# A change to a kernel

A Trainium2 kernel in raw Bass. Each change is traced through the code before it is run; then its result is given, and at the end why.

## The inputs

From the reference program:

~~~python
D_MODEL = 1024
BATCH = 1
SEQ = 1024
DEPTH = 2
MEM_LEN = 256
A_HEADS = 8
A_HEAD_DIM = 64
IDX_HEADS = 4
IDX_DIM = 64
TOPK_MAX = 256
B_HEADS = 4
B_QK_DIM = 64
B_V_DIM = 2 * B_QK_DIM
MIX_WIDTH = A_HEADS * A_HEAD_DIM + B_HEADS * B_V_DIM
MEM_HEADS = 4
MEM_HEAD_DIM = D_MODEL // MEM_HEADS
D_FF = 2816
CONV_WIDTH = 3
ROPE_THETA = 500000.0
ROPE_FRACTION = 4
Q_BLOCK = 128
EPS = 1e-6
SPLITS = (A_HEADS * A_HEAD_DIM, A_HEAD_DIM, A_HEAD_DIM,
          IDX_HEADS * IDX_DIM, IDX_DIM, IDX_HEADS,
          2 * B_HEADS * B_QK_DIM, 2 * B_HEADS * B_QK_DIM, B_HEADS * B_V_DIM)
IN_WIDTH = sum(SPLITS)
kernel_name = 'hybrid_dsa_diffattn_convglu_trunk'
_drawn_inputs = setup_inputs
def setup_inputs(seed: int = 0) -> dict:
    key = jax.random.key(seed)
    ks = jax.random.split(key, 24)
    f32 = jnp.float32
    def nrm(k, shape, scale):
        return jax.random.normal(k, shape, f32) * scale
    def gain(k, shape):
        return 1.0 + 0.02 * jax.random.normal(k, shape, f32)
    offset = jax.random.randint(ks[2], (BATCH, 1), 0, 1024, dtype=jnp.int32)
    positions = offset + jnp.arange(SEQ, dtype=jnp.int32)[None, :]
    return {
        'x': nrm(ks[0], (BATCH, SEQ, D_MODEL), 1.0),
        'mem': nrm(ks[1], (BATCH, MEM_LEN, D_MODEL), 1.0),
        'positions': positions,
        'mix_norm_g': gain(ks[3], (DEPTH, D_MODEL)),
        'w_in': nrm(ks[4], (DEPTH, D_MODEL, IN_WIDTH), D_MODEL ** -0.5),
        'lambda_q1': nrm(ks[5], (DEPTH, B_QK_DIM), 0.1),
        'lambda_k1': nrm(ks[6], (DEPTH, B_QK_DIM), 0.1),
        'lambda_q2': nrm(ks[7], (DEPTH, B_QK_DIM), 0.1),
        'lambda_k2': nrm(ks[8], (DEPTH, B_QK_DIM), 0.1),
        'diff_norm_g': gain(ks[9], (DEPTH, B_V_DIM)),
        'w_out': nrm(ks[10], (DEPTH, MIX_WIDTH, D_MODEL), MIX_WIDTH ** -0.5),
        'mem_attn_norm_g': gain(ks[11], (DEPTH, D_MODEL)),
        'mem_norm_g': gain(ks[12], (DEPTH, D_MODEL)),
        'w_q_mem': nrm(ks[13], (DEPTH, D_MODEL, D_MODEL), D_MODEL ** -0.5),
        'w_kv_mem': nrm(ks[14], (DEPTH, D_MODEL, 2 * D_MODEL), D_MODEL ** -0.5),
        'w_o_mem': nrm(ks[15], (DEPTH, D_MODEL, D_MODEL), D_MODEL ** -0.5),
        'ffn_norm_g': gain(ks[16], (DEPTH, D_MODEL)),
        'w_gate_up': nrm(ks[17], (DEPTH, D_MODEL, 2 * D_FF), D_MODEL ** -0.5),
        'conv_w': nrm(ks[18], (DEPTH, CONV_WIDTH, D_FF), CONV_WIDTH ** -0.5),
        'conv_b': nrm(ks[19], (DEPTH, D_FF), 0.02),
        'w_down': nrm(ks[20], (DEPTH, D_FF, D_MODEL), D_FF ** -0.5),
        'final_norm_g': gain(ks[21], (D_MODEL,)),
    }
def setup_inputs(seed=0):
    import zlib
    import numpy as np
    out = dict(_drawn_inputs(seed))
    spreads = {}
    factors = {'diff_norm_g': 3.555,
     'mem_attn_norm_g': 8.0,
     'mem_norm_g': 8.0,
     'ffn_norm_g': 3.036,
     'conv_b': 4.238,
     'final_norm_g': 2.742}
    for name, (base, spread) in spreads.items():
        noise = np.random.default_rng([zlib.crc32(name.encode()), seed]).standard_normal(out[name].shape)
        drawn = base * np.exp(spread * noise) if base else spread * noise
        out[name] = __import__('jax').numpy.asarray(drawn.astype(out[name].dtype))
    for name, factor in factors.items():
        out[name] = (out[name] * factor).astype(out[name].dtype)
    return out
~~~

## The kernel

This version passes the check below. Parts that the changes do not touch are left out, as marked.

~~~python
from contextlib import ExitStack
import math
import numpy as np
import concourse.bass as bass
from concourse import mybir
DEPTH, T, D, MEM, F = 2, 1024, 1024, 256, 2816
P = 128
KC = D // P
NB = T // P
HALF = 512
A_HEADS, DH, I_HEADS, B_HEADS = 8, 64, 4, 4
TOPK = 256
# ... lines 13 to 15 left out
NF = F // P
SEL = [qb for qb in range(NB) if (qb + 1) * P > TOPK]
SO = [P * qb * (qb + 1) // 2 for qb in range(NB)]
# ... lines 19 to 50 left out
UNITS = weight_units()
U = len(UNITS)
U_AT = {(k, i): n for n, (k, i, _, _) in enumerate(UNITS)}
# ... lines 54 to 63 stand in the diff
BLOCKS = sum((BLOCKS_AT[m] for m in range(7)), []) + sum(BLOCKS_THEN, [])
NBL = len(BLOCKS)
N_EARLY = sum(len(BLOCKS_AT[m]) for m in range(7))
def blocks_until(b):
# ... lines 68 to 74 stand in the diff
    kind, _, kc, _ = UNITS[n]
    return [range(0, kc // 2), range(kc // 2, kc)] if kind in ("out", "km", "vm") else [range(kc)]
def splits(n, part=-1):
    return sum(len(parts(i % U)) for i in range(n)) + range(len(parts(n % U)))[part] + 1
VECTOR_LOWS = [U_AT["km", 3], U_AT["km", 6]]
def lows(n, part=-1):
    before = sum(len(parts(i % U)) for i in range(n) if i % U not in VECTOR_LOWS)
    return before + range(len(parts(n % U)))[part] + 1
def lows_by_vector(n, part=-1):
    before = sum(len(parts(i % U)) for i in range(n) if i % U in VECTOR_LOWS)
    return before + range(len(parts(n % U)))[part] + 1
N_PROJ = U_AT["qa", 2] + 1
FIRST_ROW = {"ra": R_RA1, "iq": R_IQ, "va": R_VA, "kb": R_KB, "rb": R_RB1, "qb": R_QB, "qa": R_QA}
TILES = [n for n in range(N_PROJ) if UNITS[n][0] != "vb"]
# ... lines 89 to 99 left out
I_LAST = U_AT["kb", 2]
ROUNDS = {n: 2 for n in range(I_LAST + 2, N_PROJ)}
ROUNDS[section(U_AT["rb", 0])] = 1
for _n in (U_AT["rb", 1], U_AT["vb", (0, 0)], U_AT["vb", (0, 1)], U_AT["vb", (1, 1)]):
    ROUNDS[_n] = 3
# ... lines 105 to 111 stand in the diff
    steps = STEPS
    for u in range(len(steps) + 3):
# ... lines 114 to 122 left out
def layer_jobs():
    j = []
    for n in range(N_PROJ):
        kind, i, _, _ = UNITS[n]
# ... lines 127 to 134 left out
    for n in range(o, KV_LAST + 1):
        kind, i, _, _ = UNITS[n]
# ... lines 137 to 141 left out
    for kind, i in MEMORY:
# ... lines 143 to 182 left out
N_POOL = 3
FIRST_SEL = (B_HEADS - 1) * NB + 4
# ... lines 185 to 190 stand in the diff
    ALU, ACT, AX = mybir.AluOpType, mybir.ActivationFunctionType, mybir.AxisListType
    ctx = ExitStack()
    with ctx:
        base = (nc.sbuf_base + 63) // 64 * 64
        def at(name, shape, dt, off):
            return nc.alloc_sbuf_tensor_at(name, shape, dt, offset=base + off)
# ... lines 197 to 279 left out
        up = ab("up", [P, T])
# ... lines 281 to 310 left out
        above = cst("above", [P, sum(qb + 1 for qb in BY_ACT) * P], u8)
        nsel = len(SEL)
# ... lines 313 to 320 stand in the diff
        cnt, ties_ok = cst("cnt", [P, nsel]), cst("ties_ok", [P, nsel])
# ... lines 322 to 342 left out
        full = [sem(f"full{s}") for s in range(SETS)]
# ... lines 344 to 356 stand in the diff
        stack_dma = [sem(f"stack_dma{k}") for k in range(2)]
        v_dma = [sem(f"v_dma{k}") for k in range(2)]
        qa_last = sem("qa_last")
# ... lines 360 to 366 left out
        per_layer = {
            spill_dma: 16 * KC, mem_dma: 16, src_done: NR - 6, qhi_done: NR, qlo_done: NR, vb_read: 2,
            hi_out[0]: 8 * NR, hi_out[1]: 8 * NR, lo_out[0]: 8 * NR, lo_out[1]: 8 * NR,
            idx_done: len(SEL) * I_HEADS, exb_done: 2 * B_HEADS * NB, ab_ready: B_HEADS * NB, nba_ready: 8 * NB, exa_done: 8 * NB,
            pa_pool: 2 * N_POOL * NB, pa_dve: 2 * (4 - N_POOL) * NB, rca_ready: 8 * NB, root_done: 1, ms_done: 3, memn_done: 2, memh_done: 2, meml_done: 2, nbm_ready: 8, pm_ready: 8,
            gate_c: NF, conv_done: 2 * NF, silu_done: NF, scaled: NF - 1, ahi_done: NF, alo_done: NF, rsm_done: B_HEADS,
# ... lines 373 to 380 stand in the diff
        X_MIX, X_OUT, X_QM, X_FF = 0, KC, 2 * KC, 3 * KC
        now = {"layer": 0}
        def after(eng, s, n):
            v = now["layer"] * per_layer[s] + n
            if v > 0:
                eng.wait_ge(s, v)
# ... lines 387 to 390 left out
        def wait_full(eng, job, l=None):
            eng.wait_ge(full[J[name(job, l)] % SETS], J[name(job, l)] // SETS + 1)
        def wait_drained(eng, job, l=None):
            eng.wait_ge(drained[J[name(job, l)] % SETS], J[name(job, l)] // SETS + 1)
        def wait_unit(eng, g):
            l, n = divmod(g, U)
            kind, i, _, _ = UNITS[n]
            if kind in ("vb", "vm") and i[1] == 0:
                eng.wait_ge(vb_read if kind == "vb" else vm_read, per_layer[vb_read if kind == "vb" else vm_read] * l + i[0] + 1)
            else:
                wait_full(eng, ("VB", i[0], 1) if kind == "vb" else ("MV", i[0]) if kind == "vm" else ("unit", n), l)
        def wait_lows(eng, g, part=-1):
            if g % U in VECTOR_LOWS:
                eng.wait_ge(lo_by_vector, lows_by_vector(g, part))
            else:
# ... lines 406 to 417 stand in the diff
            else:
# ... lines 419 to 425 stand in the diff
            f, i = q // NPR + 1, q % NPR
            c = len(SUMS) * (f - 1) + SUMS.index(i)
            after(eng, gu_dma[f % 2], 32 * ((f + 1) // 2))
# ... lines 429 to 435 left out
        def quarters(f):
            gate, up_w = gu_raw[f % 2]
            return {"A11": up_w[:, 0:HALF], "A12": up_w[:, HALF:], "A21": gate[:, 0:HALF], "A22": gate[:, HALF:]}
        def weight_source(q):
# ... lines 440 to 446 stand in the diff
            if kind in ("X3", "X4", "X6"):
                return more[:, 2 * ("X3", "X4", "X6").index(kind) + k // 2, HALF * (k % 2):HALF * (k % 2 + 1)]
            a = 0 if kind in ("B11", "X7") else HALF
            return xs[:, k if kind in ("B11", "X1") else 4 + k, a:a + HALF]
        def h_quarter(k, half):
            return h_t[:, k, HALF * half:HALF * half + HALF]
# ... lines 453 to 463 left out
        def source(r):
            kind, i, _, _ = UNITS[TILES[r]]
            return turned[i] if kind in ("ra", "rb") else y[r % 2]
        def low_keys(b):
# ... lines 468 to 470 left out
        def high_keys(b):
# ... lines 472 to 484 left out
        def evacuate_ta(eng, job, v):
            _, qb, g, k = job
# ... lines 487 to 495 left out
        def _(sp):
# ... lines 497 to 652 left out
                    wait_spilled(section_tiles(U_AT["qb", 2]))
# ... lines 654 to 667 left out
        def _(pool):
            def split_lo(g):
# ... lines 670 to 681 left out
                for i, ks in enumerate(parts(g % U)):
                    pool.wait_ge(hi_done, splits(g, i))
                    w = slice(ks[0] * c, (ks[-1] + 1) * c)
                    nc.gpsimd.tensor_tensor(w_lo[s][:, w], raw[s][:, w], w_hi[s][:, w].bitcast(f32), ALU.subtract).then_inc(lo_done, 1)
# ... lines 686 to 699 stand in the diff
            def gate_up(f):
                after(pool, silu_done, f + 1)
# ... lines 702 to 704 left out
                else:
                    wait_drained(pool, ("unit", U_AT["up", 0]))
                nc.gpsimd.tensor_tensor(cv[:, f % 2, :], cv[:, f % 2, :], up[:, :], ALU.mult).then_inc(ga_done, 1)
            def normalise_probabilities():
                for v, (qb, g) in enumerate(a_units()):
                    n = (qb + 1) * P
                    for i in range(N_POOL):
                        after(pool, rca_ready, 4 * v + i + 1)
                        nc.gpsimd.tensor_scalar(p_a[:, g, i, 0:n], p_a[:, g, i, 0:n], rca[:, v % 2, i:i + 1], None, ALU.mult).then_inc(pa_pool, 1)
            split_lo(0)
            for l in range(DEPTH):
                now["layer"] = l
                for n in range(1, U + 1):
# ... lines 718 to 724 stand in the diff
                            gate_up(f)
                    if n not in VECTOR_LOWS:
# ... lines 727 to 734 left out
        def _(act):
# ... lines 736 to 786 left out
            def evacuate_t(h, qb):
# ... lines 788 to 790 left out
                if u > 3:
                    wait_full(act, ("V", *STEPS[u - 4]))
                A(pt_b[:, 0:qb + 1, c * P:(c + 1) * P], bank(job)[:, 0:(qb + 1) * P].rearrange("p (k q) -> p k q", q=P),
                  ACT.Copy).then_inc(drained_of(job), 1)
            def evacuate_v(h, qb):
# ... lines 796 to 798 left out
                if u > 3:
                    wait_drained(act, ("V", *STEPS[u - 4]))
                A(out_b[:, h, qb, :], src, ACT.Copy, scale=rcb[:, u, 0:1])
                A(sq_junk[:, u % 4, :], src, ACT.Square, scale=rcb[:, u, 0:1], accum_out=ssb[:, at_col:at_col + 1]).then_inc(drained_of(job), 1)
            rounds = [0]
# ... lines 804 to 817 stand in the diff
                act.wait_ge(cs_out, 16)
                for b, qb in reversed(list(enumerate(SEL))):
                    w = (qb + 1) * P
                    half = score[:, SO[qb]:SO[qb] + w].bitcast(u16).rearrange("p (n h) -> p n h", h=2)[:, :, 0]
                    A(low_keys(b), half, ACT.Identity, scale=low_scale[:, b:b + 1], bias=low_bias[:, b:b + 1]).then_inc(low_done, 1)
# ... lines 823 to 842 left out
            for l in range(DEPTH):
# ... lines 844 to 878 left out
                def values(p):
                    dst = (v_pair, vt)[p]
                    after(act, idx_done, len(SEL) * I_HEADS)
                    after(act, qlo_done, section_tiles(U_AT["rb", 1]))
                    for i in range(2):
                        job = ("VB", p, i)
                        wait_full(act, job)
                        for j in range(4):
                            tb = 4 * i + j
                            ins = A(dst[:, :, tb * P:(tb + 1) * P], bank(job)[:, 2 * P * j:2 * P * (j + 1)].rearrange("p (h d) -> p h d", d=P),
                                    ACT.Copy, scale=rcol[:, tb:tb + 1])
                        ins.then_inc(drained_of(job), 1)
# ... lines 891 to 930 left out
                for ev in a_events():
                    v = units.index((ev[1], ev[2])) if ev[0] in ("SA", "TA", "VA") else None
                    if ev[0] == "SA":
                        _, qb, g, i = ev
# ... lines 935 to 949 left out
                    elif ev[0] == "VA":
                        wait_full(act, ev)
                        _, qb, g = ev
# ... lines 953 to 966 left out
                for n in range(U_AT["out", 0], KV_LAST + 1):
                    if n > U_AT["out", 0]:
                        split_hi(n + 1)
                    kind, m, _, _ = UNITS[n]
                    if kind == "vm":
                        p, half = m
# ... lines 973 to 1012 left out
                for kind, i in MEMORY:
# ... lines 1014 to 1023 left out
                    elif kind == "TM":
                        if i >= 2:
                            wait_full(act, ("VM", i - 2, 1))
                        for b in range(2):
                            wait_full(act, ("TM", i, b))
                            A(ptm(i, b)[0], bank(("TM", i, b))[:, :], ACT.Copy).then_inc(pthi_done, 1)
# ... lines 1030 to 1033 left out
                def raw_parts(blocks):
                    for b in blocks:
# ... lines 1036 to 1038 left out
                        if kind == "X1":
                            after(act, up_read, k + 1)
                        kk, half = (4 + k, 1) if kind == "X3" else (k, 0)
                        A(block_at(2, b), h_quarter(kk, half), ACT.Copy,
                          scale=packs[:, l, G_FF + kk:G_FF + kk + 1]).then_inc(xraw_done, 1)
# ... lines 1044 to 1053 stand in the diff
                        else:
                            A(block_at(0, b), src, ACT.Copy, scale=packs[:, l, at:at + 1]).then_inc(xhi_done, 1)
                def product_hi(q):
# ... lines 1057 to 1063 left out
                    if q < 4:
                        wait_full(act, ("unit", U_AT["gate", 0] + q // 2))
# ... lines 1066 to 1080 left out
                for m in range(KC):
# ... lines 1082 to 1086 left out
                    wait_drained(act, ("unit", OM + m))
# ... lines 1088 to 1097 left out
                high_blocks(BLOCKS_THEN[0])
                product_hi(0)
# ... lines 1100 to 1108 stand in the diff
                        if i == 0:
                            wait_product(act, q)
                            if f > 1:
                                wait_drained(act, ("GU", f - 1))
                            A(kept[:, :], bank(("GU", f))[:, 0:HALF], ACT.Copy).then_inc(first_kept, 1)
# ... lines 1114 to 1116 left out
                        if f == 1 and i < len(BLOCKS_THEN[2]):
                            high_blocks(BLOCKS_THEN[2][i:i + 1])
                        if i == 5:
# ... lines 1120 to 1126 stand in the diff
                chunk_hi(2)
                chunk_hi(3)
                split_hi(DOWN + 1)
                gate_silu(NF - 1)
                for g, ng in enumerate(FG):
                    for m in range(KC):
# ... lines 1133 to 1142 left out
                        wait_drained(act, ("unit", U_AT["down", (g, m)]))
# ... lines 1144 to 1152 left out
        def _(dve):
# ... lines 1154 to 1156 left out
            def link(ins):
                step[0] += 1
                ins.then_inc(dve_step, 1)
                dve.wait_ge(dve_step, step[0])
                return step[0]
            def mark(ins):
                step[0] += 1
                ins.then_inc(dve_step, 1)
                return step[0]
# ... lines 1166 to 1207 left out
                    V.tensor_tensor(t_lo[slot][rows, :], bank(("unit", n))[rows, :], t_hi[slot][rows, :].bitcast(f32), ALU.subtract).then_inc(qlo_done, 1)
                    after(dve, qlo_done, r + 1)
                    dve.sem_inc(drained_of(("unit", n)), 1)
# ... lines 1211 to 1259 left out
            for l in range(DEPTH):
                now["layer"] = l
                pack = packs[:, l, :]
                dve.wait_ge(rstd_ready, 2 * l + 1)
                if l == 0:
                    dve.wait_ge(tab_step, TAB_STEPS + 2)
                else:
                    dve.wait_ge(cs_in, 16 * l)
                    dve.wait_ge(scaled, (NF - 1) * l)
                mark(V.tensor_tensor(cos_t[:, :], cs_raw[:, 0, :], rstd_in[:, :], ALU.mult))
                link(V.tensor_tensor(sin_t[:, :], cs_raw[:, 1, :], rstd_in[:, :], ALU.mult))
                def query_scales():
                    dve.wait_ge(rcol_ready, l + 1)
                    mark(V.tensor_scalar(qs[:, :], rcol[:, :], DH ** -0.5, None, ALU.mult))
                    mark(V.tensor_scalar(nqs[:, :], rcol[:, :], -DH ** -0.5, None, ALU.mult))
                def first_masks():
# ... lines 1276 to 1282 stand in the diff
                def offer():
                    dve.wait_ge(dve_step, at["probe"])
# ... lines 1285 to 1292 stand in the diff
                def count(b):
                    keys = (high_keys, low_keys)[bits[at["round"]][0]]
                    w = (BY_VEC[b] + 1) * P
                    if "count" in at:
                        dve.wait_ge(dve_step, at["count"][-2])
# ... lines 1298 to 1300 left out
                def next_probes():
                    half, bit = bits[at["round"]]
# ... lines 1303 to 1331 stand in the diff
                    for b in range(nv):
                        count(b)
# ... lines 1334 to 1338 left out
                def threshold():
                    dve.wait_ge(dve_step, at["probe"])
# ... lines 1341 to 1346 left out
                    dve.sem_inc(thr_done, 1)
# ... lines 1348 to 1357 left out
                def index_scores(blocks, c):
                    for qb in blocks:
                        n = (qb + 1) * P
                        s = score[:, SO[qb]:SO[qb] + n]
                        for h in range(I_HEADS):
# ... lines 1363 to 1369 left out
                            ins.then_inc(idx_done, 1)
# ... lines 1371 to 1376 left out
                for n in range(2, I_LAST + 2):
# ... lines 1378 to 1383 left out
                        wait_drained(dve, ("TVW",))
# ... lines 1385 to 1390 stand in the diff
                for n in range(I_LAST + 2, N_PROJ + 1):
                    prepare(n)
                    if n in ROUNDS:
# ... lines 1394 to 1467 left out
                for ev in a_events():
                    v = units.index((ev[1], ev[2])) if ev[0] in ("SA", "TA", "VA") else None
                    if ev[0] == "SA":
                        _, qb, g, i = ev
# ... lines 1472 to 1572 left out
                for kind, i in MEMORY:
# ... lines 1574 to 1585 left out
                    elif kind == "TM":
                        for b in range(2):
                            after(dve, pthi_done, 2 * i + b + 1)
                            hi, lo = ptm(i, b)
                            V.tensor_tensor(lo, bank(("TM", i, b))[:, :], hi.bitcast(f32), ALU.subtract).then_inc(drained_of(("TM", i, b)), 1)
                    else:
                        for d in range(2):
                            job = ("VM", i, d)
                            after(dve, xhi_done, 3 * KC + 2 * i + d + 1)
                            V.tensor_tensor(xs_lo[:, 2 * i + d, :], bank(job)[:, :], xs_hi[:, 2 * i + d, :].bitcast(f32),
                                            ALU.subtract).then_inc(drained_of(job), 1)
                        if i < 2:
                            mem_normalise(i + 2)
                def sum_blocks(blocks):
                    for b in blocks:
                        kind, k = b
                        if b not in SUM_FIRST:
                            continue
                        dst = block_at(2, b)
                        if b in RAW_FIRST:
                            after(dve, xraw_done, RAW_FIRST.index(b) + 1)
# ... lines 1607 to 1613 stand in the diff
                        kind, k = b
                        after(dve, xhi_done, 4 * KC + blocks_until(b))
                        hi, src = block_at(0, b).bitcast(f32), block_at(2, b)
                        at = {"X6": G_FF + k, "X7": G_FF + 4 + k}.get(kind)
                        if at is None:
                            ins = V.tensor_tensor(block_at(1, b), src, hi, ALU.subtract)
                        else:
                            ins = V.scalar_tensor_tensor(block_at(1, b), src, packs[:, l, at:at + 1], hi, ALU.mult, ALU.subtract)
                        ins.then_inc(xlo_done, 1)
                def product_sum(q):
                    if q % NPR not in SUMS or q >= NQ:
                        return
                    dst, (x0, x1, op) = wait_sum_operands(dve, q), sum_operands(q)
                    V.tensor_tensor(dst, x0, x1, op).then_inc(sum_done, 1)
                def product_lo(q):
                    if q >= NQ:
                        return
                    hi, lo = product_weights(q)
                    after(dve, phi_done, q + 1)
                    V.tensor_tensor(lo, weight_source(q), hi.bitcast(f32), ALU.subtract).then_inc(plo_done, 1)
# ... lines 1634 to 1645 left out
                for m in range(KC):
# ... lines 1647 to 1651 left out
                    if m < KC - 1:
                        if m < 4:
                            wait_drained(dve, ("unit", OM + m))
# ... lines 1655 to 1662 left out
                dve.wait_ge(rstd_ready, 2 * l + 2)
# ... lines 1664 to 1667 left out
                after(dve, gate_done, 1)
                dve.sem_inc(drained_of(job), 1)
# ... lines 1670 to 1679 stand in the diff
                V.tensor_tensor(up[:, :], bank(job)[:, :], rstd_f[:, :], ALU.mult).then_inc(drained_of(job), 1)
                a_half, b_half = slice(0, HALF), slice(HALF, T)
                for f in range(1, NF):
                    gu, guc = ("GU", f), ("GUc", f)
                    for i in range(NPR):
                        q = NPR * (f - 1) + i
                        wait_product(dve, q)
# ... lines 1687 to 1699 stand in the diff
                            g_ = gs[:, 2 + HALF:2 + T]
                            link(V.tensor_tensor(g_, bank(gu)[:, a_half], kept[:, :], ALU.add))
# ... lines 1702 to 1712 stand in the diff
                            chunk_lo(2)
                            chunk_lo(3)
                        if i == 6:
                            taps(f)
                for g, ng in enumerate(FG):
                    for m in range(KC):
# ... lines 1719 to 1726 left out
                        else:
                            wait_drained(dve, ("unit", U_AT["down", (g, m)]))
# ... lines 1729 to 1740 left out
        def _(pe):
            now["layer"] = 0
            M = nc.tensor.matmul
# ... lines 1744 to 1748 left out
            def project(n, hi=xs_hi, lo=xs_lo, cols=T, ready=None, chunk_read=None, chunks=None, order=None):
                _, _, kc, c = UNITS[n]
# ... lines 1751 to 1756 left out
                for at, k in enumerate(order):
# ... lines 1758 to 1761 left out
                    x_hi, x_lo = [chunk_at(part, chunks + k) for part in range(2)] if chunks is not None else (hi[:, k, :], lo[:, k, :])
# ... lines 1763 to 1770 left out
            def project_values(p, h):
# ... lines 1772 to 1776 left out
                for tb in range(NB):
                    dst, t = sets[tb // 4][:, (tb % 4) * c:(tb % 4 + 1) * c], slice(tb * P, (tb + 1) * P)
                    for k in range(kc):
                        kk, w = h * kc + k, slice(k * c, (k + 1) * c)
# ... lines 1781 to 1787 left out
            def project_memory_values(p, h):
# ... lines 1789 to 1792 left out
                for b in range(2):
                    to, t = dst[:, HALF * b:HALF * b + c], slice(b * P, (b + 1) * P)
                    for i, ks in enumerate(parts(n)):
                        wait_lows(pe, g, i)
                        for k in ks:
                            kk, w = h * kc + k, slice(k * c, (k + 1) * c)
# ... lines 1799 to 1833 left out
            for l in range(DEPTH):
# ... lines 1835 to 1841 left out
                for n in range(1, N_PROJ):
                    kind, i, _, _ = UNITS[n]
# ... lines 1844 to 1878 left out
                for ev in b_events()[:-B_LATE]:
                    dst = claim(ev)
                    if ev[0] == "S":
                        _, h, qb, c = ev
# ... lines 1883 to 1896 left out
                for ev in a_events():
# ... lines 1898 to 1900 left out
                    if ev[0] == "SA":
                        _, qb, g, i = ev
# ... lines 1903 to 1914 left out
                    elif ev[0] == "TA":
                        _, qb, g, k0 = ev
# ... lines 1917 to 1934 left out
                for n in range(U_AT["out", 0], KV_LAST + 1):
                    kind, m, _, _ = UNITS[n]
# ... lines 1937 to 1952 left out
                def mem_scores(h):
# ... lines 1954 to 1956 left out
                    for c in range(2):
                        job = ("SM", h, c)
                        dst = claim(job)
                        for i in range(4):
                            t, to = slice((4 * c + i) * P, (4 * c + i + 1) * P), dst[:, i * MEM:(i + 1) * MEM]
# ... lines 1962 to 1967 left out
                for kind, i in MEMORY:
# ... lines 1969 to 1982 left out
                    else:
# ... lines 1984 to 1986 left out
                        for d in range(2):
# ... lines 1988 to 1990 left out
                            for b in range(2):
                                wait_drained(pe, ("TM", i, b))
                                hi, lo = ptm(i, b)
# ... lines 1994 to 2005 left out
                for f in range(1, NF):
                    pair = claim(("GU", f))
                    for i, (kind, to) in enumerate(PRODUCTS):
                        q = NPR * (f - 1) + i
                        if to == "c":
                            dst = claim(("GUc", f))[:, 0:HALF]
# ... lines 2012 to 2026 stand in the diff
                for g, ng in enumerate(FG):
# ... lines 2028 to 2052 left out
    qa, ka, va, qi, ki, wi, qb, kb, vb = np.split(np.arange(IN_W), np.cumsum([512, 64, 64, 256, 64, 4, 512, 512]))
# ... lines 2054 to 2082 left out
~~~

## The check

Each version is built for the chip and then run in the instruction-level simulator with its race detector on. The run must end, and the outputs must be finite and agree with the reference within bounds. A version can fail by a data race, a semaphore race, a deadlock, NaN or inf, wrong values, a read of memory that it has not written, or a refusal by the build. The simulator fills memory that was never written with NaN and refuses most reads of bytes that still belong to an earlier tile.

## Change 1, to the kernel above

~~~diff
--- before.py
+++ after.py
@@ -54,10 +54,10 @@
 F0 = [sum(FG[:g]) for g in range(len(FG))]
 OM, DOWN = U_AT["om", 0], U_AT["down", (0, 0)]
 KV_LAST = U_AT["vm", (3, 1)]
-PRODUCTS = [("B22", "a"), ("B11", "b"), ("X1", "c"), ("X3", "a"), ("X4", "b"), ("X6", "a"), ("X7", "b")]
+PRODUCTS = [("B22", "a"), ("B11", "b"), ("X3", "a"), ("X4", "b"), ("X1", "c"), ("X6", "a"), ("X7", "b")]
 NPR = len(PRODUCTS)
 NQ = NPR * (NF - 1)
-SUMS = [0, 1, 2, 5, 6]
+SUMS = [0, 1, 4, 5, 6]
 BLOCKS_AT = {m: [("X6", m)] for m in range(4)}
 BLOCKS_AT.update({m: [("X4", m - 4), ("X3", m - 4)] for m in range(4, 7)})
 BLOCKS_THEN = [[("X4", 3), ("X3", 3)], [("X1", k) for k in range(4)], [("X7", k) for k in range(4)]]
@@ -68,7 +68,7 @@
     i = BLOCKS.index(b)
     return i + 1 + KC * (i >= N_EARLY)
 RAW_FIRST = [b for b in BLOCKS if b[0] in ("X1", "X3", "X4")]
-SUM_FIRST = [b for b in BLOCKS if b[0][0] == "X" and b[0] != "X7"]
+SUM_FIRST = [b for b in BLOCKS if b[0][0] == "X"]
 CHUNK_AT = [0, 1, 2, 3] + [8, 9, 10, 11, 4, 5, 6, 7] + [0, 1, 2, 3, 12] + [13, 8, 9, 10, 11]
 SPLIT_AT = {(g - 1, m + KC - FG[g]): F0[g] + m for g in range(1, len(FG)) for m in range(FG[g])}
 def parts(n):
@@ -105,7 +105,7 @@
 STEPS = [(h, NB - 1 - i if h % 2 else i) for h in range(B_HEADS) for i in range(NB)]
 STEP_AT = {step: u for u, step in enumerate(STEPS)}
 POOL_SPLITS = range(U_AT["qb", 0], N_PROJ + 1)
-B_STEPS = [u for u, (_, qb) in enumerate(STEPS) if qb < NB // 2][:33 - sum(ROUNDS.values())]
+B_STEPS = [u for u, (_, qb) in enumerate(STEPS) if qb < NB // 2][:32 - sum(ROUNDS.values())]
 B_LATE = 3
 def b_events():
     ev = []
@@ -185,6 +185,7 @@
 assert FIRST_SEL > B_STEPS[-1] + 1
 BY_VEC, BY_ACT = SEL[:3], SEL[3:]
 TAB_STEPS = 12
+REFUSED = 16384.0
 NORMS = 3
 def program(nc, x, mem, pos, cols, gfin, w_in, w_out, w_q, w_kv, w_o, w_gu, w_dn, ident_in, vecs_in, cmask_in, h_spill, qk_spill, v_spill, cs_spill, act_spill, out):
     f32, f32r, i32, i16, u16, u8, i8 = (mybir.dt.float32, mybir.dt.float32r, mybir.dt.int32, mybir.dt.int16, mybir.dt.uint16, mybir.dt.uint8, mybir.dt.int8)
@@ -313,8 +314,8 @@
         thr_i = cst("thr_i", [P, nsel], i32)
         nv = len(BY_VEC)
         search_at = TAB + 3 * KB
-        (probe, base_p, over, need, below, keys_n) = (
-            at(n, [P, nsel], f32, search_at + 32 * k) for k, n in enumerate(("probe", "base_p", "over", "need", "below", "keys_n")))
+        (probe, base_p, over, need, below, keys_n, refused, fewest) = (
+            at(n, [P, nsel], f32, search_at + 32 * k) for k, n in enumerate(("probe", "base_p", "over", "need", "below", "keys_n", "refused", "fewest")))
         (top, below_zero, low_scale, low_bias, low) = (
             at(n, [P, nsel], f32, search_at + 320 + 32 * k) for k, n in enumerate(("top", "below_zero", "low_scale", "low_bias", "low")))
         top_i, low_i, key, flip = (at(n, [P, nsel], i32, search_at + 480 + 32 * k) for k, n in enumerate(("top_i", "low_i", "key", "flip")))
@@ -344,13 +345,13 @@
         drained = [sem(f"drained{s}") for s in range(SETS)]
         w_dma = [sem(f"w_dma{s}") for s in range(2)]
         (hi_done, lo_done, sq_done, acc_done, y_done, xhi_done, xlo_done, pack_dma, spill_dma, mem_dma,
-         dve_step, src_done, idx_done, exb_done, vm_read, kmhi_done, vmhi_done, qmhi_done, pthi_done, rcolm_ready, sum_pool, x7_done, lo_by_vector, ab_ready, nba_ready, rca_ready,
+         dve_step, src_done, idx_done, exb_done, vm_read, kmhi_done, vmhi_done, qmhi_done, pthi_done, rcolm_ready, sum_pool, lo_by_vector, ab_ready, nba_ready, rca_ready,
          rstd_ready, exa_done, pa_pool, pa_dve, root_done, lam_step, ms_done, memn_done, memh_done, meml_done, nbm_ready, pm_ready,
          gate_c, conv_done, silu_done, ahi_done, alo_done, rsm_done, sum_done, phi_done, plo_done, product_done, first_kept, second_read, c12_read, c21_read, gate_done, ga_done, xraw_done, xsum_done, up_read, qhi_done, qlo_done, vb_read, v_out, idx_dma, idx_rest, qa_dma, probe_done, count_done, low_done, thr_done, halves_go,
          cs_out, cs_in, rcol_step, rcol_ready, xs_read, scaled) = (sem(n) for n in (
              "hi_done", "lo_done", "sq_done", "acc_done", "y_done", "xhi_done", "xlo_done", "pack_dma", "spill_dma",
              "mem_dma", "dve_step", "src_done", "idx_done",
-             "exb_done", "vm_read", "kmhi_done", "vmhi_done", "qmhi_done", "pthi_done", "rcolm_ready", "sum_pool", "x7_done", "lo_by_vector", "ab_ready", "nba_ready", "rca_ready", "rstd_ready", "exa_done", "pa_pool", "pa_dve", "root_done", "lam_step", "ms_done",
+             "exb_done", "vm_read", "kmhi_done", "vmhi_done", "qmhi_done", "pthi_done", "rcolm_ready", "sum_pool", "lo_by_vector", "ab_ready", "nba_ready", "rca_ready", "rstd_ready", "exa_done", "pa_pool", "pa_dve", "root_done", "lam_step", "ms_done",
              "memn_done", "memh_done", "meml_done", "nbm_ready", "pm_ready", "gate_c", "conv_done", "silu_done",
              "ahi_done", "alo_done", "rsm_done", "sum_done", "phi_done", "plo_done", "product_done", "first_kept", "second_read", "c12_read", "c21_read", "gate_done", "ga_done", "xraw_done", "xsum_done", "up_read", "qhi_done", "qlo_done", "vb_read", "v_out", "idx_dma", "idx_rest",
              "qa_dma", "probe_done", "count_done", "low_done", "thr_done", "halves_go", "cs_out", "cs_in", "rcol_step", "rcol_ready", "xs_read", "scaled"))
@@ -373,8 +374,8 @@
             sum_done: len(SUMS) * (NF - 1) - 2, phi_done: NQ, plo_done: NQ, product_done: (NPR - 2) * (NF - 1), first_kept: NF - 1, second_read: NF - 1,
             c12_read: NF - 1, c21_read: NF - 1, gate_done: NF, ga_done: NF, xraw_done: len(RAW_FIRST), xsum_done: len(SUM_FIRST),
             up_read: KC - 1, gu_dma[0]: 32 * ((NF - 1) // 2), gu_dma[1]: 32 * (NF // 2), act_out[0]: 8 * NF, act_out[1]: 8 * NF,
-            vm_read: 4, kmhi_done: KC, vmhi_done: 4, qmhi_done: KC, pthi_done: 8, rcolm_ready: 1, x7_done: 4, sum_pool: 2,
-            v_out: 16, idx_dma: 16 * 18, idx_rest: 16 * 6, qa_dma: 16 * 24, qa_last: 16 * 6, v_dma[0]: 16, v_dma[1]: 16, probe_done: 33, count_done: 33 * len(BY_ACT), low_done: len(SEL), thr_done: 1,
+            vm_read: 4, kmhi_done: KC, vmhi_done: 4, qmhi_done: KC, pthi_done: 8, rcolm_ready: 1, sum_pool: 2,
+            v_out: 16, idx_dma: 16 * 18, idx_rest: 16 * 6, qa_dma: 16 * 24, qa_last: 16 * 6, v_dma[0]: 16, v_dma[1]: 16, probe_done: 32, count_done: 32 * len(BY_ACT), low_done: len(SEL), thr_done: 1,
             xhi_done: 5 * KC + NBL, xlo_done: 4 * KC + NBL, xs_read: KC - 1,
             stack_dma[0]: 16 * 36, stack_dma[1]: 16 * 36, back_dma[0]: 16 * 4, back_dma[1]: 16 * 4}
         per_layer.update({act_in[k]: 16 * len(range(k, NF, KC)) for k in range(KC)})
@@ -406,12 +407,12 @@
                 eng.wait_ge(lo_done, lows(g, part))
         def wait_product(eng, q):
             f, i = q // NPR + 1, q % NPR
-            if i == 2:
+            if i == 4:
                 wait_full(eng, ("GUc", f))
             elif i == NPR - 1:
                 wait_full(eng, ("GU", f))
             else:
-                after(eng, product_done, (NPR - 2) * (f - 1) + i + (i < 2))
+                after(eng, product_done, (NPR - 2) * (f - 1) + i + (i < 4))
         def wait_sum(eng, q):
             if q < 2:
                 after(eng, sum_pool, q + 1)
@@ -419,7 +420,7 @@
                 after(eng, sum_done, len(SUMS) * (q // NPR) + SUMS.index(q % NPR) - 1)
         def sum_operands(q):
             a = quarters(q // NPR + 1)
-            x0, x1, op = {0: ("A11", "A12", ALU.add), 1: ("A21", "A22", ALU.add), 2: ("A11", "A22", ALU.add),
+            x0, x1, op = {0: ("A11", "A12", ALU.add), 1: ("A21", "A22", ALU.add), 4: ("A11", "A22", ALU.add),
                           5: ("A21", "A11", ALU.subtract), 6: ("A12", "A22", ALU.subtract)}[q % NPR]
             return a[x0], a[x1], op
         def wait_sum_operands(eng, q):
@@ -440,7 +441,7 @@
             f, i = q // NPR + 1, q % NPR
             if i in SUMS:
                 return w_sum[(len(SUMS) * (f - 1) + SUMS.index(i)) % 2][:, :]
-            return quarters(f)["A11" if i == 3 else "A22"]
+            return quarters(f)["A11" if i == 2 else "A22"]
         def block_at(part, b):
             kind, k = b
             xs, more = ((xs_hi, act_hi), (xs_lo, act_lo), (xs_raw, act_raw))[part]
@@ -686,14 +687,6 @@
             def first_sum(q):
                 dst, (x0, x1, op) = wait_sum_operands(pool, q), sum_operands(q)
                 nc.gpsimd.tensor_tensor(dst, x0, x1, op).then_inc(sum_pool, 1)
-            def last_blocks():
-                after(pool, xsum_done, SUM_FIRST.index(BLOCKS_THEN[1][-1]) + 1)
-                for k in range(4):
-                    if k < 3:
-                        after(pool, up_read, 4 + k + 1)
-                    else:
-                        wait_full(pool, ("unit", U_AT["up", 0]))
-                    nc.gpsimd.tensor_tensor(block_at(2, ("X7", k)), h_quarter(4 + k, 0), h_quarter(4 + k, 1), ALU.add).then_inc(x7_done, 1)
             def scale_up(f):
                 wait_drained(pool, ("GU", f))
                 nc.gpsimd.tensor_tensor(up[:, 0:HALF], up[:, 0:HALF], rstd_f[:, 0:HALF], ALU.mult).then_inc(scaled, 1)
@@ -718,7 +711,6 @@
                     if n == DOWN:
                         first_sum(0)
                         first_sum(1)
-                        last_blocks()
                         gate_up(0)
                         for f in range(1, NF - 1):
                             scale_up(f)
@@ -804,14 +796,14 @@
             def count_above():
                 r = rounds[0] = rounds[0] + 1
                 after(act, probe_done, r)
-                keys = high_keys if r <= 17 else low_keys
+                keys = high_keys if r <= 16 else low_keys
                 a = 0
                 for b, qb in enumerate(BY_ACT):
                     w = (qb + 1) * P
                     A(signs[:, a:a + w], keys(nv + b), ACT.Sign, scale=-1.0, bias=probe[:, nv + b:nv + b + 1],
                       accum_out=below[:, nv + b:nv + b + 1]).then_inc(count_done, 1)
                     a += w
-                if r == 17:
+                if r == 16:
                     lower_halves()
             def lower_halves():
                 act.wait_ge(halves_go, now["layer"] + 1)
@@ -1044,10 +1036,7 @@
                 def high_blocks(blocks):
                     for b in blocks:
                         kind, k = b
-                        if kind == "X7":
-                            after(act, x7_done, k + 1)
-                        else:
-                            after(act, xsum_done, SUM_FIRST.index(b) + 1)
+                        after(act, xsum_done, SUM_FIRST.index(b) + 1)
                         src, at = block_at(2, b), {"X6": G_FF + k, "X7": G_FF + 4 + k}.get(kind)
                         if at is None:
                             A(block_at(0, b), src, ACT.Copy).then_inc(xhi_done, 1)
@@ -1100,9 +1089,9 @@
                 product_hi(1)
                 raw_parts(BLOCKS_THEN[1])
                 gate_conv(0)
-                high_blocks(BLOCKS_THEN[1])
                 product_hi(2)
                 product_hi(3)
+                high_blocks(BLOCKS_THEN[1])
                 for f in range(1, NF):
                     for i in range(NPR):
                         q = NPR * (f - 1) + i
@@ -1120,7 +1109,7 @@
                             if f == NF - 1:
                                 split_hi(DOWN)
                             gate_conv(f)
-                        if f == NF - 1 and i == 3:
+                        if f == NF - 1 and i == 4:
                             wait_product(act, q)
                             chunk_hi(0)
                             chunk_hi(1)
@@ -1276,7 +1265,7 @@
                     link(V.memset(score[:, 0:SO[SEL[0]]], 0.0))
                     for qb in range(SEL[0]):
                         mark(V.tensor_copy(score[:, SO[qb] + qb * P:SO[qb] + (qb + 1) * P], cmask))
-                bits = [(half, bit) for half in range(2) for bit in list(range(15, -1, -1)) + ([None] if half == 0 else [])]
+                bits = [(half, bit) for half in range(2) for bit in range(15, -1, -1)]
                 at = {"round": 0}
                 def first_probe(half):
                     at["probe"] = mark(V.memset(probe[:, :], (0.0 if half == 0 else 32768.0) - 0.5))
@@ -1285,8 +1274,6 @@
                     dve.sem_inc(probe_done, 1)
                 def bases():
                     half, bit = bits[at["round"]]
-                    if bit is None:
-                        return
                     d = float(2 ** (bit - 1)) if bit else 0.0
                     dve.wait_ge(dve_step, at["probe"])
                     at["base"] = mark(V.tensor_scalar(base_p[:, :], probe[:, :], d, None, ALU.add))
@@ -1303,29 +1290,31 @@
                     r = at["round"] = at["round"] + 1
                     dve.wait_ge(dve_step, max(at["count"][-1], at["base"]))
                     after(dve, count_done, len(BY_ACT) * r)
-                    if bit is None:
-                        link(V.tensor_tensor(need[:, :], need[:, :], below[:, :], ALU.subtract))
-                        link(V.tensor_tensor(need[:, :], need[:, :], keys_n[:, :], ALU.add))
-                        return
                     link(V.tensor_tensor(over[:, :], below[:, :], need[:, :], ALU.is_gt))
                     at["probe"] = mark(V.scalar_tensor_tensor(probe[:, :], over[:, :], -float(2 ** bit), base_p[:, :], ALU.mult, ALU.add))
+                    if half == 0:
+                        at["refused"] = mark(V.scalar_tensor_tensor(refused[:, :], over[:, :], -REFUSED, below[:, :], ALU.mult, ALU.add))
+                        dve.wait_ge(dve_step, at["refused"])
+                        at["fewest"] = mark(V.tensor_tensor(fewest[:, :], fewest[:, :], refused[:, :], ALU.min))
                     if (half, bit) == (0, 0):
                         upper_found()
                 def upper_found():
                     dve.wait_ge(dve_step, at["probe"])
                     link(V.tensor_scalar(top[:, :], probe[:, :], 0.5, None, ALU.add))
-                    mark(V.tensor_scalar(probe[:, :], probe[:, :], 1.0, None, ALU.add))
                     at["probe"] = link(V.tensor_scalar(below_zero[:, :], top[:, :], 0.0, None, ALU.is_lt))
                     mark(V.tensor_scalar(low_scale[:, :], below_zero[:, :], -2.0, 1.0, ALU.mult, ALU.add))
                     link(V.tensor_scalar(low_bias[:, :], below_zero[:, :], 65535.0, None, ALU.mult))
                     dve.sem_inc(halves_go, 1)
+                    dve.wait_ge(dve_step, at["fewest"])
+                    link(V.tensor_tensor(need[:, :], need[:, :], fewest[:, :], ALU.subtract))
+                    link(V.scalar_tensor_tensor(need[:, :], need[:, :], -REFUSED, keys_n[:, :], ALU.add, ALU.add))
                 def lower_keys():
                     for j, (b, qb) in enumerate(reversed(list(enumerate(SEL)))):
                         after(dve, low_done, j + 1)
                         at["probe"] = mark(V.scalar_tensor_tensor(low_keys(b), high_keys(b), top[:, b:b + 1], low_keys(b), ALU.is_equal, ALU.mult))
                     first_probe(1)
                 def start_round():
-                    if at["round"] == 17:
+                    if at["round"] == 16:
                         lower_keys()
                     offer()
                     bases()
@@ -1385,6 +1374,7 @@
                     seen = index_scores(I_BLOCKS.get(n - 1, []), seen)
                 for b, qb in enumerate(SEL):
                     mark(V.memset(keys_n[:, b:b + 1], float((qb + 1) * P)))
+                    mark(V.memset(fewest[:, b:b + 1], float((qb + 1) * P) - REFUSED))
                     mark(V.memset(need[:, b:b + 1], float((qb + 1) * P - (TOPK if b < nv else 2 * TOPK))))
                 dve.wait_ge(dve_step, step[0])
                 first_probe(0)
@@ -1607,7 +1597,13 @@
                             kk, half, op = {"X1": (4 + k, 1, ALU.add), "X3": (k, 1, ALU.subtract), "X4": (4 + k, 0, ALU.subtract)}[kind]
                             ins = V.scalar_tensor_tensor(dst, h_quarter(kk, half), packs[:, l, G_FF + kk:G_FF + kk + 1], dst, ALU.mult, op)
                         else:
-                            ins = V.tensor_tensor(dst, h_quarter(k, 0), h_quarter(k, 1), ALU.add)
+                            if kind == "X7":
+                                if k < 3:
+                                    after(dve, up_read, 4 + k + 1)
+                                else:
+                                    wait_full(dve, ("unit", U_AT["up", 0]))
+                            kk = k if kind == "X6" else 4 + k
+                            ins = V.tensor_tensor(dst, h_quarter(kk, 0), h_quarter(kk, 1), ALU.add)
                         ins.then_inc(xsum_done, 1)
                 def low_blocks(blocks):
                     for b in blocks:
@@ -1670,10 +1666,9 @@
                 product_lo(0)
                 product_lo(1)
                 sum_blocks(BLOCKS_THEN[1])
-                product_sum(2)
-                low_blocks(BLOCKS_THEN[1])
                 product_lo(2)
                 product_lo(3)
+                product_sum(4)
                 taps(0)
                 job = ("unit", U_AT["up", 0])
                 wait_full(dve, job)
@@ -1687,13 +1682,13 @@
                         if i == 1:
                             after(dve, first_kept, f)
                             V.tensor_tensor(kept[:, :], bank(gu)[:, b_half], kept[:, :], ALU.add).then_inc(second_read, 1)
-                        elif i == 2:
+                        elif i == 4:
                             after(dve, second_read, f)
                             V.tensor_tensor(kept[:, :], bank(guc)[:, a_half], kept[:, :], ALU.subtract).then_inc(drained_of(guc), 1)
-                        elif i == 3:
+                        elif i == 2:
                             after(dve, ga_done, f)
                             V.tensor_tensor(up[:, b_half], bank(gu)[:, a_half], rstd_f[:, b_half], ALU.mult).then_inc(c12_read, 1)
-                        elif i == 4:
+                        elif i == 3:
                             V.tensor_tensor(gs[:, 2:2 + HALF], bank(gu)[:, b_half], rstd_f[:, a_half], ALU.mult).then_inc(c21_read, 1)
                         elif i == 5:
                             wait_drained(dve, guc)
@@ -1702,11 +1697,16 @@
                             V.tensor_tensor(g_, g_, rstd_f[:, b_half], ALU.mult).then_inc(gate_done, 1)
                         elif i == 6:
                             V.tensor_tensor(up[:, a_half], bank(gu)[:, b_half], kept[:, :], ALU.add).then_inc(drained_of(gu), 1)
-                        product_lo(q + 4)
+                        if q == 1:
+                            low_blocks(BLOCKS_THEN[1])
+                            product_lo(4)
+                        if q:
+                            product_lo(q + 4)
                         product_sum(q + 5)
-                        if f == 1 and i < len(BLOCKS_THEN[2]):
-                            low_blocks(BLOCKS_THEN[2][i:i + 1])
-                        if f == NF - 1 and i == 3:
+                        if f == 1:
+                            sum_blocks(BLOCKS_THEN[2][i:i + 1])
+                            low_blocks(BLOCKS_THEN[2][i - 1:i] if i else [])
+                        if f == NF - 1 and i == 4:
                             chunk_lo(0)
                             chunk_lo(1)
                         if f == NF - 1 and i == 6:
@@ -2012,15 +2012,15 @@
                         else:
                             dst = pair[:, 0:HALF] if to == "a" else pair[:, HALF:T]
                         after(pe, plo_done, q + 1)
-                        if i >= 3:
-                            after(pe, (first_kept, second_read, c12_read, c21_read)[i - 3], f)
+                        if i in (2, 3, 5, 6):
+                            after(pe, {2: first_kept, 3: second_read, 5: c12_read, 6: c21_read}[i], f)
                         hi, lo = product_weights(q)
                         for k in range(KC // 2):
                             if f == 1 and kind[0] == "X":
                                 after(pe, xlo_done, X_FF + blocks_until((kind, k)))
                             x_hi, x_lo = block_at(0, (kind, k)), block_at(1, (kind, k))
                             wk = slice(k * P, (k + 1) * P)
-                            M(dst, hi[:, wk], x_hi, start=(k == 0 and i < 3), stop=False, skip_group_check=True)
+                            M(dst, hi[:, wk], x_hi, start=(k == 0 and (i < 2 or to == "c")), stop=False, skip_group_check=True)
                             M(dst, hi[:, wk], x_lo, start=False, stop=False, skip_group_check=True)
                             ins = M(dst, lo[:, wk], x_hi, start=False, stop=(k == KC // 2 - 1), skip_group_check=True)
                         ins.then_inc(full_of(("GUc", f)) if to == "c" else full_of(("GU", f)) if i == NPR - 1 else product_done, 1)
~~~

### Trace

1. Hunks in order.
   - `PRODUCTS` moves X1 ("c") from index 2 to 4, and `SUMS` becomes `[0,1,4,5,6]`.
   - `SUM_FIRST` takes in X7.
   - `B_STEPS` uses 32.
   - `REFUSED` is added, with the [P,6] f32 tiles `refused` and `fewest` at `search_at`+192 and +224.
   - Semaphore `x7_done` goes. `probe_done` becomes 32 and `count_done` 32·3 per layer.
   - `wait_product`, `sum_operands` and `weight_source` are re-indexed.
   - GpSimd loses `last_blocks`.
   - ScalarE: limit 17 becomes 16, X7 waits on `xsum_done`, X1 high blocks follow `product_hi(3)`, and `chunk_hi(0)` moves to i=4.
   - VectorE: the 17th round goes, the `fewest` arithmetic arrives, X7 sums are made here, and evacuation and low blocks are reordered.
   - TensorE: waits and start flags are re-indexed.

2. Does the search still yield the same `need`? Before, an extra round probed `top+0.5` and set `need = need - below + keys_n`. A round refuses a probe when `below > need`. The binary search ends at `top-0.5`, and its smallest refused probe is `top+0.5`. `refused = over*-16384 + below`, so a refused count lies near -16384 and an accepted one within ±1024. The minimum picks the refused entries, and the smallest of those. If none is refused, the memset `(qb+1)*P - REFUSED` stands for "all below", right for the direct count and for the sign sum (all keys below gives n). Then `need - fewest` followed by `+ -REFUSED + keys_n` cancels 16384. All values are small integers, exact in fp32. The formula agrees.

3. Ordering of the new search operations. `at["refused"]` is marked, `dve.wait_ge(dve_step, at["refused"])` follows, then the `min`. The previous `fewest` write has a smaller step number, so that wait covers it. Could ScalarE overwrite `below` while `refused` reads it? The next `offer()` issues `probe_done` on the same queue after the `at["refused"]` wait, so no. The next `refused` write is preceded by the wait on `at["count"][-1]`, marked after the previous `fewest`. `upper_found` waits `at["fewest"]` and links both writes to `need`. The first `fewest` is written before `dve.wait_ge(dve_step, step[0])`.

4. Space: eight 32-byte slots end at 256, and `top` begins at 320. The printed names do not overlap. Whether a left-out tile lies in the gap is not printed.

5. Round counts. `bits` has 32 entries, with indices 0-15 for half 0. At `at["round"] == 16`, `lower_keys` runs before `offer`. ScalarE at r=16 counts, then waits `halves_go`. VectorE gives that in `upper_found`, after `count_done` of round 16, which ScalarE has already posted. `B_STEPS` plus `ROUNDS` makes 32. The caller lines that place start and finish are left out, but the printed chain has no cycle.

6. `product_done` counts. The products that increment it are i=0,1,2,3,5, five per f. `wait_product` gives 1,2,3,4 for i=0..3 and 5 for i=5; i=4 uses the GUc full count and i=6 the GU full count. For f=2 the offsets start at 5; for the last f=21, at 100. These agree with `NPR-2`.

7. PSUM. Start flags fall on i=0 (a), i=1 (b) and i=4 (c) only; X3, X4, X6 and X7 accumulate. X3 into a waits `first_kept`, X4 into b waits `second_read`, X6 waits `c12_read` (VectorE i=2), X7 waits `c21_read` (i=3). Each rewrite follows the read of its 512-column half. The Trainium skill says that a matmul without start accumulates where bits are set and that two engines on one bank collide; the start flags keep the first rule and these waits the second. c is claimed at i=4 and drained by VectorE at i=4 before the next `wait_drained(dve, guc)` at i=5. `kept` is changed at i=1 and i=4 and read at i=5, behind `second_read` and the guc drain.

8. Sums and low parts. `product_sum(4)` runs before the loop, then q=0 gives 5, q=1 gives 6, q=2 gives 7: indices rise in order. Sum 4 is the third, slot 0, last used by product 0, whose `product_lo(0)` is earlier. Low parts: 0,1,2,3, then at q=1 both 4 and 5, then 6 at q=2. So `plo_done` remains an ordered count. Sum 6 reuses sum 4's slot after `product_lo(4)` at q=1. Raw quarters go to i=2 (A11) and i=3 (A22), matching X3 and X4. Sum index 6 still comes after the raw reads.

9. X7. VectorE waits `up_read` 5, 6, 7 or the full up unit, the conditions GpSimd had; `BLOCKS_THEN[1]` sums precede on the same queue. ScalarE's X7 high block waits the X7 index of `xsum_done`. In f=1, VectorE sums X7 0 at i=0, and at i=1 sums block 1 and does low block 0, which ScalarE made at its i=0. At i=4 it does low block 3. PE reads X7 at i=6 after `xlo_done`. X1 low blocks come at q=1, before PE needs them at i=4, and before X7's low blocks, so `blocks_until` counts hold.

10. Can f=1 deadlock? ScalarE high block i waits for VectorE at i. VectorE i=1 needs `phi_done` 6 before its X7 sum. That sits in `product_hi(5)`, whose call is in left-out lines ahead of `high_blocks(BLOCKS_THEN[2][i:i+1])`, if in that group. VectorE i=2 now waits `ga_done` 1, which needs `silu_done` 1. The ScalarE `gate_silu(f - 1)` call inside the loop is left out. If it came at i=3 or later, ScalarE i=2 would wait for X7 block 2, behind that wait, and the loop would close. At i=2 or earlier, printed before the X7 high block, there is no cycle. No printed line shows the harmful placement.

11. Neighbours. `gs[:, 2:2+HALF]` is written one step earlier, at i=3, after the previous `taps(f-1)` at i=6. `up[:, b_half]` retains `ga_done`. `chunk_hi(0)` and `chunk_lo(0)` at i=4 come after X3's last product, whichever slots of the block storage they use. Removing `last_blocks` leaves GpSimd `first_sum` then `gate_up(0)`, which keeps its own waits.

12. Weighing. The counts, flags, banks and search arithmetic all close. The riskiest new access is `up[:, b_half]` at i=2, closed against GpSimd by `after(dve, ga_done, f)`; its remaining exposure is the unseen place of the silu. The forecast is that the version passes.

Verdict before the run: it passes the check (chance of passing: 77 in 100).

### Result

The version passed the check. It also gave the right result on a Trainium2 chip.

## Why change 1 passed

A near version failed with a data race:

~~~text
RaceCondition: Single-core race (core 0)
WRITE(xs_hi_49) without proper synchronization with prior op READ(xs_hi_49) which is PE instruction #6183, but this WRITE is only synchronized with PE instructions through #6180.
Prior Instruction I-21031 :  PE Matmult out=[dt.float32@ps2_set:[[1024, 128], [1, 512]]] in=[dt.float32r@xs_hi_49_set+512:[[8192, 128], [1, 512]], dt.float32r@w_lo0_60_set:[[1024, 128], [1, 128]]] start_tensor_calc=False stop_tensor_calc=False tile_size=(128, 128) tile_position=(0, 0) 
[cut]
~~~

From that version to this one:

~~~diff
--- before.py
+++ after.py
@@ -1110,5 +1110,5 @@
                                 split_hi(DOWN)
                             gate_conv(f)
-                        if f == NF - 1 and i == 3:
+                        if f == NF - 1 and i == 4:
                             wait_product(act, q)
                             chunk_hi(0)
@@ -1707,5 +1707,5 @@
                             sum_blocks(BLOCKS_THEN[2][i:i + 1])
                             low_blocks(BLOCKS_THEN[2][i - 1:i] if i else [])
-                        if f == NF - 1 and i == 3:
+                        if f == NF - 1 and i == 4:
                             chunk_lo(0)
                             chunk_lo(1)
~~~

The easiest place to break it is the last pair's reuse of activation storage. `PRODUCTS` now puts X1 at i = 4. `block_at` sends X1 block k to `xs[:, k, HALF:]`, so TensorE still reads xs chunks 0 to 3 there. In its context lines, `CHUNK_AT` starts with 0, 1, so `chunk_hi(0)` and `chunk_hi(1)` most likely overwrite those chunks; their bodies are left out. `if f == NF - 1 and i == 4:` followed by `wait_product(act, q)` keeps it right: for i = 4 that is `wait_full(eng, ("GUc", f))`, signalled by X1's last matmul.

The near version kept i == 3, whose wait reaches only as far as X4. Its message fits exactly. The unsynchronised read is `xs_hi` at +512 in rows of 8192, which is chunk 0, second half: X1, k = 0. Order was proven through #6180, which fits X4's last matmul; #6183 is the third after it, the `lo[:, wk]`, `x_hi` product, and its weights are `w_lo0`. The writer is not named; likely `chunk_hi(0)` on ScalarE. `chunk_lo` moves in the same way, presumably for `xs_lo`, since its body is left out; a race there alone was not run. The deciding rule comes from the message and the code: a write on one engine needs a wait reaching the last earlier reader on another engine.

The trace in hindsight. The forecast was right, but the risk the near version exposes was closed for a wrong reason. Step 11, "come after X3's last product, whichever slots of the block storage they use", is false: X3 ends at i = 2, the deciding reader is X1 at i = 4, and slots matter, since X7 still reads xs chunks 4 to 7 at i = 6. Step 7, "read at i=5", omits that `kept` is read at i = 6 too. The counts in steps 6 and 8 recompute correctly. Step 10 rested on the left-out silu call; the passing run settles that no deadlock arises. Step 4's gap and step 5's callers also rested on left-out lines and held.

To carry over. When a reorder moves a product later, find which storage its operands read and check that every later overwrite of that storage waits for that product's own completion, not for the index it used to follow.
